# A change to a kernel

A Trainium2 kernel in raw Bass. Each change is traced through the code before it is run; then its result is given, and at the end why.

## The inputs

From the reference program:

~~~python
D_MODEL = 1024
BATCH = 1
SEQ = 256
DEPTH = 1
MOBA_HEADS = 8
MOBA_HEAD_DIM = 64
MOBA_BLOCK = 256
MOBA_TOPK = 3
MOBA_QCHUNK = 64
SWA_Q_HEADS = 8
SWA_KV_HEADS = 2
SWA_HEAD_DIM = 64
SWA_WINDOW = 128
SWA_BLOCK = 128
MEM_HEADS = 4
MEM_HEAD_DIM = 128
MEM_LEN = 256
NUM_BUCKETS = 32
MAX_EXACT = NUM_BUCKETS // 2
REL_MAX_DISTANCE = 128
N_SELF_HEADS = MOBA_HEADS + SWA_Q_HEADS
FFN_HIDDEN = 2816
CONV_WIDTH = 3
RMS_EPS = 1e-6
MOBA_W = MOBA_HEADS * MOBA_HEAD_DIM
SWA_QW = SWA_Q_HEADS * SWA_HEAD_DIM
SWA_KVW = SWA_KV_HEADS * SWA_HEAD_DIM
MEM_W = MEM_HEADS * MEM_HEAD_DIM
IN_SPLITS = (MOBA_W, MOBA_W, MOBA_W, SWA_QW, SWA_KVW, SWA_KVW, MEM_W, D_MODEL, D_MODEL, D_MODEL)
IN_WIDTH = 3 * MOBA_W + SWA_QW + 2 * SWA_KVW + MEM_W + 3 * D_MODEL
DEPTH_2 = 2
CTX_LEN = 256
GRID_W = 64
N_HEADS = 8
HEAD_DIM = 64
V_DIM = 2 * HEAD_DIM
QK_W = N_HEADS * 2 * HEAD_DIM
ATTN_WIDTH = N_HEADS * V_DIM
N_FGROUPS = 4
FGROUP_DIM = 128
FOURIER_WIDTH = N_FGROUPS * FGROUP_DIM
def setup_inputs(seed=0):
    out = dict(first_inputs(seed))
    for name, value in second_inputs(seed + 1).items():
        if name != "x":
            out[name + "_2"] = value
    return out
def setup_inputs(seed=0):
    import zlib
    import numpy as np
    out = dict(_drawn_inputs(seed))
    spreads = {}
    factors = {'ffn_conv_b': 3.426,
     'b_mod_2': 7.388,
     'b_gate_2': 27.836,
     'lam_params_2': 8.0,
     'subln_g_2': 5.131}
    for name, (base, spread) in spreads.items():
        noise = np.random.default_rng([zlib.crc32(name.encode()), seed]).standard_normal(out[name].shape)
        drawn = base * np.exp(spread * noise) if base else spread * noise
        out[name] = __import__('jax').numpy.asarray(drawn.astype(out[name].dtype))
    for name, factor in factors.items():
        out[name] = (out[name] * factor).astype(out[name].dtype)
    return out
~~~

## The kernel

This version passes the check below. Parts that the changes do not touch are left out, as marked.

~~~python
import math
from contextlib import ExitStack
import numpy as np
import concourse.bass as bass
from concourse import mybir
P = 128
D = 1024
KD = D // P
S = 256
T = 2 * S
F = 2816
KF = F // P
# ... lines 13 to 15 left out
MOD_TILES = N_MOD * KD
MOD_PAIRS = MOD_TILES // 2
PAIR_STEPS = 2 * KD + 2
BLK = 256
# ... lines 20 to 22 left out
T_LAG, O_LAG = 3, 4
HANK = 3 * P
CTX, LAT = 0, 1
# ... lines 26 to 34 left out
COL = {}
# ... lines 36 to 65 left out
        at = C_DFT + 2 * HALF * tt
# ... lines 67 to 85 left out
        self.total, self.before = {}, {}
    def add(self, step, **counts):
        self.before[step] = dict(self.total)
        for k, n in counts.items():
            self.total[k] = self.total.get(k, 0) + n
    def at(self, step, key):
        return self.before[step].get(key, 0)
class Gemm:
    def __init__(self, plan, name, src, blocks, per, kt, cols, gpb, banks, mod=0, mod_bodies=None, acc=0, whole=False,
                 shift=None, token_major=False, counted=True, uses=1, late=None, ring=2):
        self.token_major = token_major
        self.late = late
        self.name, self.src, self.kt, self.cols = name, src, kt, cols
        self.per, self.bodies, self.gpb, self.banks = per, blocks // per, gpb, banks
        self.blocks, self.ring = blocks, ring
        self.first = plan.total.get("blk", 0)
        self.raw0 = [plan.total.get(f"raw{n}", 0) for n in range(4)]
        self.g0 = plan.total.get("grp", 0)
        self.mod = mod
        self.mod_bodies = (range(self.bodies) if mod_bodies is None else mod_bodies) if mod else range(0)
        self.first_pair = plan.total.get("pair_mod", 0)
        self.first_step = plan.total.get("mod_steps", 0)
        self.skipped = mod * self.mod_bodies.start
        self.shift, self.shift_halves = shift if shift else (None, 0)
        self.n_pairs = mod * len(self.mod_bodies) - (1 if shift and mod == 2 else 0)
# ... lines 111 to 114 left out
        counts = {f"b{b}": self.bodies * uses for b in banks if counted}
# ... lines 116 to 124 left out
        plan.add(name, blk=blocks, grp=blocks * gpb, **counts)
        self.use0 = {b: plan.at(name, f"b{b}") for b in banks}
    def pairs(self, i, back=0):
        if isinstance(i, int) and i - back not in self.mod_bodies:
            return []
        n = self.mod - (1 if isinstance(i, int) and self.mod == 2 and self.shift and i == self.bodies - 1 else 0)
        return [tuple(i * (self.mod * by) + (first + (m - self.skipped - self.mod * back) * by)
                      for first, by in ((self.first_pair, 1), (self.first_step, PAIR_STEPS)))
                for m in range(n)]
    def done(self, i, n):
        return self.g0 + self.gpb * self.per * i + n
    def half(self, t, block):
        if self.cols == P:
            a, b = (0, DOWN_HALF) if t == 0 else (DOWN_HALF, self.kt)
            return block[:, a * P:b * P].rearrange("p (k n) -> p k n", n=P)
        return block[:, 0:self.kt * BLK].rearrange("p (k n) -> p k n", n=BLK)[:, :, t * P:(t + 1) * P]
    def raw_slot(self, i, c):
        if self.ring == 4:
# ... lines 143 to 146 left out
    def loaded(self, i, c):
        i, c = i + c // self.per, c % self.per
        n = self.raw_slot(i, c)
        if self.ring == 4:
            return n, self.raw0[n] + (i if self.per == 4 else (i * self.per + c) // 4) + 1
        return n, self.raw0[n] + i * (self.per // 2) + c // 2 + 1
    def freed(self, i, c, t):
        return self.done(i, self.gpb * c + (self.gpb if self.token_major else t + 1))
    def parts(self, i, c, t):
        return i * (2 * self.per) + (2 * (self.first + c) + t + 1)
    def taken(self, i, bank):
        return self.use0[bank] + i + 1
def make_plan(a):
    plan, gemms = Plan(), {}
    def gemm(name, src, blocks, per=2, kt=KD, cols=BLK, gpb=2, banks=(0, 1, 2, 3), **kinds):
        gemms[name] = Gemm(plan, name, src, blocks, per, kt, cols, gpb, banks, **kinds)
    def norm(name, kind, summed=False, halves=1):
        plan.add(name, sq=0 if summed else KD, sums=1 if summed else KD, diag=1, bc=1, xn=KD * halves, b4=1, **kind)
    def late_norm(name, passes=KD, halves=2):
        plan.add(name, sums=1, diag=1, bc=1, xn=KD * halves, b4=1, u=passes,
                 early=KD, free=KD - 1, scaled=2)
        return {"late": name}
    TO_U, TO_X = {"u": KD}, {"upd": KD}
    def cols(w, first):
        return lambda j: w[:, bass.ds(j * BLK + first, BLK)].rearrange("(k p) n -> p k n", p=P)
    def pairs(w):
        return lambda j, c: w[:, bass.ds(j * BLK + c * F, BLK)].rearrange("(k p) n -> p k n", p=P)
    def down(w):
        return lambda j, c: w[c * DOWN_KT * P:(c + 1) * DOWN_KT * P, bass.ds(j * P, P)] \
            .rearrange("(k p) n -> p k n", p=P)
    w_in, w_kv = a["w_in"][0], a["w_mem_kv"][0]
    plan.add("boot_mem", b6=1)
    plan.add("n_mem", u=KD)
    gemm("k_me", cols(w_kv, 0), 2)
    plan.add("boot_x", b4=2, b5=1, b6=1, b7=1)
    plan.add("n_mix", diag=1, bc=1, xn=KD, u=KD)
    gemm("v_me", cols(w_kv, 512), 2, gpb=1, banks=(0, 2), token_major=True)
    gemm("qk_mb", cols(w_in, 0), 4, mod=1)
    plan.add("boot_rest", b4=4, b5=4)
    gemm("v_mb", cols(w_in, 1024), 2, gpb=1, banks=(0, 2), mod=1, token_major=True)
    gemm("q_sw", cols(w_in, 1536), 2, mod=1)
    gemm("kv_sw", cols(w_in, 2048), 1, per=1, banks=(0, 1))
# ... lines 189 to 195 stand in the diff
    norm("n_mix_post", TO_X, summed=True)
    norm("n_ffn", TO_U)
    gemm("up1", pairs(a["w_ffn_up"][0]), 22)
    plan.add("mod_00", turn=1, b7=1)
    gemm("down1", down(a["w_ffn_down"][0]), 16, per=4, kt=DOWN_KT, cols=P, banks=(0, 1), acc=2, ring=4)
    plan.add("ctx_norm", diag=1, bc=1, xn=KD, u=KD)
    norm("n_ffn_post", TO_X, summed=True)
    for l in range(LAYERS):
        last = l == LAYERS - 1
        w = a["w_in_2"][l]
        halves = 1 if last else 2
        if l == 0:
            norm("n0_0", TO_U)
            first = {}
        else:
            first = late_norm(f"n0_{l}")
        gemm(f"up_{l}0", pairs(a["ffn_w_in_2"][l, 0]), 22, mod=1 if last else 2, mod_bodies=range(1, 11), banks=(0, 1), **first)
        plan.add(f"mod_{l}1", turn=1, b7=1)
        gemm(f"down_{l}0", down(a["ffn_w_out_2"][l, 0]), 16, per=4, kt=DOWN_KT, cols=P, banks=(0, 1),
             mod=1, acc=2, whole=True, shift=(f"n1_{l}", halves))
        first = late_norm(f"n1_{l}", passes=2 * KD // halves)
        gemm(f"q_{l}", cols(w, 0), 4, **first)
        gemm(f"k_{l}", cols(w, 1024), 4, mod=1 if last else 0)
        gemm(f"f_{l}", cols(w, 3072), 2, gpb=halves, banks=(0, 2) if last else (0, 1, 2, 3),
             mod=1 if last else 0, token_major=True)
# ... lines 221 to 223 left out
        gemm(f"four_out_{l}", cols(a["w_four_out_2"][l], 0), 4, kt=4, banks=(4, 5), uses=2)
# ... lines 225 to 227 left out
        plan.add(f"att_{l}", b3=units, unit=units, o=KD)
        gemm(f"attn_out_{l}", cols(a["w_attn_out_2"][l], 0), 4, mod=0 if last else 1, counted=False)
        plan.add(f"mod_{l}2", turn=1, b7=1)
        gemm(f"w_o_{l}", cols(a["w_o_2"][l], 0), 4, acc=4, whole=True, shift=(f"n2_{l}", halves))
        first = late_norm(f"n2_{l}", halves=halves)
        gemm(f"up_{l}1", pairs(a["ffn_w_in_2"][l, 1]), 22, mod=0 if last else 1, mod_bodies=range(1, 11),
# ... lines 234 to 236 left out
        gemm(f"down_{l}1", down(a["ffn_w_out_2"][l, 1]), 16, per=4, kt=DOWN_KT, cols=P, banks=(0, 1),
             mod=0 if last else 2, acc=2, whole=not last, shift=None if last else (f"n0_{l + 1}", 2),
             ring=4 if last else 2)
# ... lines 240 to 242 left out
    for l in range(LAYERS):
        for i, step in enumerate((f"up_{l - 1}1" if l else "gates1_2", f"up_{l}0", f"attn_out_{l}")):
            assert gemms[step].first_pair + gemms[step].n_pairs >= MOD_PAIRS * l + MOD_PAIRS // 3 * (i + 1)
    for st in gemms.values():
        n = st.n_pairs
        assert n <= 2 or st.first_pair // MOD_PAIRS == (st.first_pair + n - 1) // MOD_PAIRS
    return plan, gemms
def two_blocks(nc, a, out):
    f32, f32r = mybir.dt.float32, mybir.dt.float32r
    ACT, ALU, AX = mybir.ActivationFunctionType, mybir.AluOpType, mybir.AxisListType
    plan, gemms = make_plan(a)
    stream = list(gemms.values())
    scratch = nc.dram_tensor("bias_tables", (2, 8, 512), f32, kind="Internal").ap()
    ctx = ExitStack()
    with ctx:
        def sb(name, shape, dt=f32, on=ctx):
            return on.enter_context(nc.sbuf_tensor(name, shape, dt))
# ... lines 260 to 262 left out
        w_hi = [sb(f"w_hi{n}", [P, 2048], f32r) for n in range(2)]
        w_lo = [sb(f"w_lo{n}", [P, 2048], f32r) for n in range(2)]
# ... lines 265 to 276 left out
        mod = sb("mod", [P, MOD_TILES, 2])
# ... lines 278 to 307 left out
        branch = tok[:, :, :, :].rearrange("p a b n -> p (a b n)").rearrange("p (j t) -> p j t", t=S)
# ... lines 309 to 331 left out
        o1_hi = sb("o1_hi", [P, 12, S], f32r, on=a1)
        o1_lo = sb("o1_lo", [P, 12, S], f32r, on=a1)
# ... lines 334 to 374 left out
        bank = [ctx.enter_context(nc.psum_tensor(f"bank{b}", [P, 512], f32)) for b in range(8)]
# ... lines 376 to 382 left out
        def load_block(queue, st, i, c):
# ... lines 384 to 392 left out
            slot = raw_of(st, n)[:, 0:st.kt * st.cols].rearrange("p (k n) -> p k n", k=st.kt)
            queue.dma_start(slot, src).then_inc(raw_ready[n], 16)
# ... lines 395 to 409 left out
        lo_ready = sem("lo_ready")
# ... lines 411 to 413 left out
        group_done = sem("group_done")
        taken = [sem(f"taken{b}") for b in range(8)]
# ... lines 416 to 468 left out
        o_ready = sem("o_ready")
# ... lines 470 to 480 left out
        UNITS1 = [("moba", h) for h in range(8)] + [("swa", h) for h in range(8)] + [("mem", h) for h in range(4)]
# ... lines 482 to 579 left out
        def _(sp):
# ... lines 581 to 593 left out
            def body(st, i):
                ring_before = st is not stream[0] and stream[stream.index(st) - 1].ring == 4
                for c in range(st.per):
# ... lines 597 to 599 left out
                    if not act_loads(st) or isinstance(i, int) and i * st.per + c < 3:
                        if not (isinstance(s, int) and s < 1):
                            sp.wait_ge(lo_ready, s)
# ... lines 603 to 656 left out
        def _(pool):
            def low_half(st, i, c, t):
                slot = (st.first + c) % 2
                block = raw_of(st, st.raw_slot(i, c))
                pool.wait_ge(hi_ready, st.parts(i, c, t))
                pool.tensor_tensor(st.half(t, w_lo[slot]), st.half(t, block), st.half(t, w_hi[slot]).bitcast(f32),
                                   ALU.subtract).then_inc(lo_ready, 1)
# ... lines 664 to 678 left out
            for st in stream:
# ... lines 680 to 686 left out
                elif st is stream[0]:
                    low_half(st, 0, 0, 0)
                    pool.wait_ge(lo_ready, 2)
# ... lines 690 to 700 left out
        def _(act):
            table_calls = [0]
            load_rows(act, True)
            def hi_half(st, i, c, t):
                n, _ = st.loaded(i, c)
                act.activation(st.half(t, w_hi[(st.first + c) % 2]), st.half(t, raw_of(st, n)), ACT.Copy).then_inc(hi_ready, 1)
# ... lines 707 to 709 left out
            def split(s, halves=(0, 1)):
# ... lines 711 to 716 left out
                for t in halves:
                    if s >= 2:
# ... lines 719 to 721 left out
                        act.wait_ge(group_done, old.freed(q // old.per, q % old.per, 1 if whole else t))
                    hi_half(st, 0, s - st.first, t)
            def split_two_ahead(st, i, c, final, halves=(0, 1)):
                if final and c + 2 >= st.per:
                    return split(st.first + st.per * (st.bodies - 1) + c + 2, halves)
                block_loaded(st, i, c + 2)
                for t in halves:
                    act.wait_ge(group_done, st.freed(i, c, t))
                    hi_half(st, i, c + 2, t)
                    if t == 0 and act_loads(st) and not (isinstance(i, int) and st.per * i + c + 3 >= st.blocks):
                        act.wait_ge(lo_ready, st.parts(i, c + 1, 1))
                        load_block(act, st, i, c + 3)
            def split_half(st, c, t):
                block_loaded(st, 0, c + 2)
                act.wait_ge(group_done, st.freed(0, c, t))
                hi_half(st, 0, c + 2, t)
            def gemm(name, evac=None, unrolled=False, table=None, first=None):
                st = gemms[name]
                def pick_table(i):
                    if table is not None:
                        act.wait_ge(table_set, i + (table_calls[0] + 1))
                        act.activation(table_pick[:, 0:1], eps[0:1, 0:1], table).then_inc(table_set, 1)
                def body(i, final):
                    pick_table(i)
                    for c in range(st.per):
                        evac_first = final and c == st.per - 1 or st.token_major
                        if evac is not None and evac_first:
                            evac(st, i, c)
                        split_two_ahead(st, i, c, final)
                        if evac is not None and not evac_first:
                            evac(st, i, c)
                if first is not None:
                    first(st, lambda: pick_table(0))
                start = 0 if first is None else 1
                if unrolled or st.bodies - 1 == start + 1:
                    for i in range(start, st.bodies - 1):
                        body(i, False)
                elif st.bodies - 1 > start:
                    whole = st.bodies - 1 - (1 if act_loads(st) else 0)
                    with act.Fori(start, whole) as i:
                        body(i, False)
                    if act_loads(st):
                        body(whole, False)
                body(st.bodies - 1, True)
                if table is not None:
                    table_calls[0] += st.bodies
            def rows_gemm(name, rows, halves, nxt=None, beside=None, gain=None):
# ... lines 769 to 773 left out
                def tile(i, t, final):
# ... lines 775 to 784 left out
                    if gain is not None:
                        act.activation(fin[:, at, :], src, ACT.Copy, scale=col[:, bass.ds(n + COL[gain], 1)]).then_inc(fin_ready, 1)
# ... lines 787 to 798 left out
                def body(i, final):
# ... lines 800 to 802 left out
                    for c in range(st.per):
                        for t in range(2):
                            if final and beside is not None:
                                beside(c, t)
                            done = 2 * c + t if st.per == 2 else c // 2
# ... lines 808 to 820 left out
            def copy_tiles(dst, cols):
                def evac(st, i, c):
                    for t in range(2):
                        act.wait_ge(group_done, st.done(i, 2 * c + t + 1))
                        b = 2 * c + t
                        act.activation(dst[:, bass.ds(i * 4 + b, 1), cols], bank[b][:, 0:cols.stop - cols.start]
                                       .rearrange("p (o t) -> p o t", o=1), ACT.Copy).then_inc(taken[b], 1)
                return evac
            def copy_rows(dst, first, tiles):
                per_block = tiles // 2
                def evac(st, i, c):
                    for t in range(per_block):
                        act.wait_ge(group_done, st.done(i, per_block * c + t + 1))
# ... lines 834 to 849 left out
            def hi_tiles(name, w, t0, tiles=range(KD)):
                for k in tiles:
                    act.wait_ge(xn_ready, plan.at(name, "xn") + k + 1)
                    act.activation(u_hi[:, k, t0:t0 + w], normed(k)[:, 0:w], ACT.Copy).then_inc(u_part, 1)
# ... lines 854 to 861 left out
            def late_first(name, late_tile, func, w_sums, n_sums=1, extra=None, busy=None, evac=None):
                i_mod, passes, x0, f0 = int(name[1]), late_passes(name), plan.at(name, "xn"), plan.at(name, "free")
                sc0 = plan.at(name, "scaled")
                def take(st, t):
                    act.wait_ge(group_done, st.done(0, t + 1))
                    if busy is not None:
                        act.wait_ge(hid_prod, busy)
                    act.activation(late_tile(t), bank[t][:, 0:S * len(gemm_halves(name))], ACT.Copy).then_inc(late_copied, 1)
# ... lines 870 to 876 left out
                def hi(st, n):
# ... lines 878 to 881 left out
                    else:
                        act.wait_ge(group_done, st.done(0, 2))
# ... lines 884 to 911 left out
            def late_rows(dst, cols):
                def evac(st, t):
                    act.wait_ge(group_done, st.done(0, t + 1))
                    act.activation(dst[:, t, cols], bank[t][:, 0:cols.stop - cols.start], ACT.Copy).then_inc(taken[t], 1)
                return evac
            def silu_tiles(w, base):
                def evac(st, i, c):
                    if c == 0:
                        for t in range(2):
                            act.wait_ge(group_done, st.done(i, t + 1))
# ... lines 922 to 951 left out
            gemm("k_me", copy_tiles(k_me, slice(0, S)))
# ... lines 953 to 963 left out
            gemm("qk_mb", copy_tiles(qk_mb, slice(0, S)))
# ... lines 965 to 976 left out
            gemm("q_sw", copy_tiles(q_sw, slice(0, S)))
            def kv_sw(st, i, c):
                act.wait_ge(group_done, st.done(0, 1))
                for kv in range(2):
                    for to in range(2):
                        ins = act.activation(k_sw[64 * to:64 * to + 64, kv, :], bank[0][64 * kv:64 * kv + 64, 0:S], ACT.Copy)
                ins.then_inc(taken[0], 1)
                act.wait_ge(group_done, st.done(0, 2))
                values = bank[1][:, 0:2 * P].rearrange("p (t n) -> p t n", t=2)
                act.activation(v_sw[:, 0, :, :], values, ACT.Copy)
                act.activation(v_sw[:, 1, :, 0:64], values[:, :, 64:P], ACT.Copy)
                act.activation(v_sw[:, 1, :, 64:P], values[:, :, 0:64], ACT.Copy).then_inc(taken[1], 1)
            gemm("kv_sw", kv_sw)
            gemm("q_me", copy_tiles(q_me, slice(0, S)))
            bias_rows(1)
            def exp1(n):
                kind, h = UNITS1[n]
# ... lines 994 to 1003 left out
                ins.then_inc(taken[SCORE1[n % 4]], 1)
            def copy_pt1(n):
                act.wait_ge(pt_done, n + 1)
                if n >= 2:
                    act.wait_ge(o_done, n - 1)
                act.activation(p_t[:, n % 2, :, :], bank[2 + n % 2][:, :].rearrange("p (k q) -> p k q", k=2), ACT.Copy) \
                   .then_inc(taken[2 + n % 2], 1)
            def out_hi1(n):
                rows, tile = out_place(n)
                act.wait_ge(o_done, n + 1)
                act.activation(o1_hi[rows, tile, :], bank[4 + n % 2][rows, 0:S], ACT.Copy).then_inc(o_part, 1)
            for n in range(len(UNITS1) + O_LAG + 1):
                if n >= O_LAG + 1:
                    out_hi1(n - O_LAG - 1)
                if T_LAG <= n < len(UNITS1) + T_LAG:
# ... lines 1019 to 1025 stand in the diff
                    for t in range(2):
                        b = 2 * c + t
                        act.wait_ge(group_done, st.done(i, b + 1))
                        kw = {} if bias is None else {"bias": col[:, bass.ds(i * 4 + (b + bias), 1)]}
                        act.activation(bank[b][:, 0:w], bank[b][:, 0:w], ACT.Sigmoid, **kw).then_inc(gate_ready, 1)
                return evac
            for n in range(3):
                gemm(f"gates1_{n}", gates(S))
            rows_gemm("w_out", y, [LAT])
            mean_root("n_mix_post", S, 1)
            squares("n_ffn", lambda k: x[:, k, S:T], lambda k: [(updated, k + 1)])
            mean_root("n_ffn", S, KD)
            hi_tiles("n_ffn", S, S)
            def conv_tiles(st, i, c):
                for t in range(2):
                    act.wait_ge(group_done, st.done(i, 2 * c + t + 1))
# ... lines 1042 to 1054 left out
            def context_rows(c, t):
                for k in range(4 * c + 2 * t, 4 * c + 2 * t + 2 if c < 2 else 0):
                    act.wait_ge(xn_ready, plan.at("ctx_norm", "xn") + k + 1)
                    act.activation(u_hi[:, k, 0:S], normed(k)[:, 0:S], ACT.Identity, bias=mod[:, k, CTX:CTX + 1]).then_inc(u_part, 1)
# ... lines 1059 to 1062 left out
            for k in range(KD):
                act.wait_ge(xn_ready, plan.at("n0_0", "xn") + k + 1)
                act.activation(u_hi[:, k, S:T], normed(k)[:, 0:S], ACT.Identity, bias=mod[:, k, LAT:LAT + 1]).then_inc(u_part, 1)
            def layer(l):
# ... lines 1067 to 1076 left out
                gemm(f"k_{l}", copy_tiles(k2, slice(0, T)))
                gemm(f"f_{l}", copy_rows(f2, 2 * q_h[0], 2 * len(q_h)))
                slots = v_slots(l)
                def values(st, i, c):
                    for t in range(4):
                        _, n, step = slots[(2 * i + c) * 4 + t]
                        if n is not None and step == 0:
# ... lines 1084 to 1086 left out
                            act.activation(full[:, :, 0:HALF], waves, ACT.Copy)
                            act.activation(full[:, 0, HALF:S], waves[:, 0, HALF - 2:0:-1], ACT.Copy)
                            act.activation(full[:, 1, HALF:S], waves[:, 1, HALF - 2:0:-1], ACT.Copy, scale=-1.0).then_inc(taken[5], 1)
                        if t % 2 == 1:
                            b = 2 * c + t // 2
                            act.wait_ge(group_done, st.done(i, b + 1))
                            at = (2 * i + c) * BLK
                            act.activation(v2[:, at // P:at // P + 2, t - 1:t + 1, :],
                                           bank[b][:, :].rearrange("p (t h n) -> p h t n", t=2, h=2), ACT.Copy) \
# ... lines 1096 to 1099 left out
                U = len(UNITS1) + u0
# ... lines 1101 to 1112 left out
                def take_tile(name, i, c, t):
                    st, j = gemms[name], 4 * i + 2 * c + t
                    act.wait_ge(group_done, st.done(i, 2 * c + t + 1))
                    b_gate = 2 * KD * l + j
                    src = bank[4 + t][:, 0:wm]
                    if name == f"four_out_{l}":
                        act.activation(fourier(j)[:, span(m_h)], src, ACT.Copy).then_inc(taken[4 + t], 1)
# ... lines 1120 to 1125 left out
                def refill(name, i, c, t):
                    old = gemms[name]
                    for st, j, d, half in refilled(name, i, c, t):
                        block_loaded(st, j, d)
                        act.wait_ge(group_done, old.freed(i, c, t))
                        hi_half(st, j, d, half)
                def copy_pt(n):
                    h, half, qb = units[n]
                    kt = 4 if half == LAT else 2
# ... lines 1135 to 1137 left out
                    act.activation(a_t[:, n % 4, 0:kt, :], bank[3][:, 0:kt * P].rearrange("p (k q) -> p k q", k=kt), ACT.Copy) \
# ... lines 1139 to 1187 left out
        def _(dve):
# ... lines 1189 to 1332 left out
            def shift_products(name):
# ... lines 1334 to 1336 left out
                slot, count = after.loaded(0, 0)
                dve.wait_ge(raw_ready[slot], 16 * count)
# ... lines 1339 to 1341 left out
            def gemm(name, evac=None, unrolled=False, first=None):
                st = gemms[name]
                if evac is None and not st.mod:
                    return
                def body(i, **final):
                    for pair, step in st.pairs(i):
                        mod_pair(st, pair, step)
                    if evac is not None:
                        evac(st, i, **final)
                if first is not None:
                    first(st)
                start = 0 if first is None else 1
                if unrolled or st.bodies <= 2:
                    for i in range(start, st.bodies):
                        body(i)
                else:
                    with dve.Fori(start, st.bodies) as i:
                        body(i)
# ... lines 1360 to 1411 left out
            def take_columns(done, first, n, b):
                dve.wait_ge(boot_done, done)
# ... lines 1414 to 1422 left out
            dve.tensor_tensor(st0.half(1, w_lo[0]), st0.half(1, raw[0]), st0.half(1, w_hi[0]).bitcast(f32), ALU.subtract) \
               .then_inc(lo_ready, 1)
# ... lines 1425 to 1486 left out
            def out1(n):
                rows, tile = out_place(n)
                dve.wait_ge(o_part, n + 1)
                dve.tensor_tensor(o1_lo[rows, tile, :], bank[4 + n % 2][rows, 0:S], o1_hi[rows, tile, :].bitcast(f32), ALU.subtract) \
                   .then_inc(o_ready, 1)
            n_units = len(UNITS1)
# ... lines 1493 to 1508 left out
            def copy_y(per):
                def tile(st, i, t, final):
                    dve.wait_ge(group_done, st.done(i, per * (t + 1)))
# ... lines 1512 to 1543 left out
            def modulation(l, i):
# ... lines 1545 to 1547 left out
                b0, g0 = COL[f"b_mod{l}"] + i * n, COL["norm_g"] + (3 * l + i) * KD
# ... lines 1549 to 1556 left out
            def ffn(name, base, w):
                def body(st, i):
                    dve.wait_ge(hid_ready, i * 2 + (base + 1))
                    for t in range(2):
                        dve.wait_ge(group_done, st.done(i, 3 + t))
# ... lines 1562 to 1575 left out
            def residual(i_mod, halves, per, nxt=None):
                def tile(st, i, t, final):
                    dve.wait_ge(group_done, st.done(i, per(t)))
# ... lines 1579 to 1609 left out
            def layer(l):
# ... lines 1611 to 1684 left out
                def head_lo(h):
                    dve.wait_ge(head_part, KD * l + h + 1)
                    dve.scalar_tensor_tensor(o2_lo[:, h, span(q_h)], bank[3][:, 0:wq], sub_g[:, l:l + 1],
                                             o2_hi[:, h, span(q_h)].bitcast(f32), ALU.mult, ALU.subtract).then_inc(o_ready, 1)
# ... lines 1689 to 1701 left out
                dve.wait_ge(o_ready, o0 + KD)
                def merge(st, i):
                    for b in range(4):
# ... lines 1705 to 1707 left out
                        dve.wait_ge(group_done, st.done(i, b + 1))
# ... lines 1709 to 1734 left out
        def _(pe):
# ... lines 1736 to 1739 left out
            def three(dst, hi, lo, m_hi, m_lo, first, final, swap=False):
                for n, (w, m) in enumerate(((hi, m_hi), (hi, m_lo), (lo, m_hi))):
                    s, v = (m, w) if swap else (w, m)
                    ins = pe.matmul(dst, s, v, start=first and n == 0, stop=final and n == 2)
                return ins
# ... lines 1745 to 1764 left out
            def gemm(name, block_of, ready=None, unrolled=False, late=None, final=None):
                st = gemms[name]
                def body(i, ready=None, begin=0):
                    for c in range(begin, st.per):
                        slot = (st.first + c) % 2
                        if ready is not None and c == begin:
                            block_of(st, i, c, slot, ready)
                        else:
                            block_of(st, i, c, slot)
                if late is not None:
                    late(st)
                    if st.late is not None:
                        body(0, ready, 1)
                    body(1)
                    if st.bodies > 2:
                        with pe.Fori(2, st.bodies) as i:
                            body(i)
                elif (st.shift or final is not None) and st.bodies > 2:
                    with pe.Fori(0, st.bodies - 1) as i:
                        body(i)
                    if final is not None:
                        final()
                    body(st.bodies - 1)
                elif unrolled or st.bodies == 1:
                    for i in range(st.bodies):
                        body(i, ready if i == 0 else None)
                elif ready is not None:
                    body(0, ready)
                    with pe.Fori(1, st.bodies) as i:
                        body(i)
                else:
                    with pe.Fori(0, st.bodies) as i:
                        body(i)
            def claim_tile(st, i, b):
                pe.wait_ge(taken[b], i + st.use0[b]) if st.use0[b] > 0 or not isinstance(i, int) else None
            def features(m_hi, m_lo, width, after=None, claim=claim_tile):
                def block_of(st, i, c, slot, ready=None):
# ... lines 1802 to 1805 left out
                    if ready is not None:
                        pe.wait_ge(lo_ready, st.parts(i, c, 1))
                        for t in range(2):
                            claim(st, i, 2 * c + t)
                        for k in range(st.kt):
# ... lines 1811 to 1816 left out
                            for t in range(2):
# ... lines 1818 to 1820 left out
                                if k == st.kt - 1:
                                    ins.then_inc(group_done, 1)
                        return
                    for t in range(2):
                        pe.wait_ge(lo_ready, st.parts(i, c, t))
# ... lines 1826 to 1828 left out
                        ins.then_inc(group_done, 1)
# ... lines 1830 to 1846 left out
            def token_rows(t0, tiles, after=None):
                def block_of(st, i, c, slot):
                    pe.wait_ge(lo_ready, st.parts(i, c, 1))
                    for t in range(tiles):
# ... lines 1851 to 1858 left out
                        if t % 2 == 1:
                            ins.then_inc(group_done, 1)
# ... lines 1861 to 1863 left out
            def down_strips(h_hi, h_lo, w, base):
                def block_of(st, i, c, slot):
# ... lines 1866 to 1869 left out
                    for k in range(DOWN_KT):
                        if k in (0, DOWN_HALF):
                            pe.wait_ge(lo_ready, st.parts(i, c, k // DOWN_HALF))
# ... lines 1873 to 1876 left out
                        if k in (DOWN_HALF - 1, DOWN_KT - 1):
                            ins.then_inc(group_done, 1)
# ... lines 1879 to 1881 left out
            def column_sums(name, w, summed=True, tiles=range(KD)):
                if tiles.start == 0:
                    claim(name, 4)
                if not summed:
                    parts = [sq[:, k, :] for k in range(KD)]
                elif name in LATE:
                    parts = [root[:, 0, 0:w]]
                else:
                    parts = [root[:, 0, 0:w], xn[:, 1, 0:w]]
# ... lines 1891 to 1911 left out
            def late_block(name, cols, width, claim_of, after):
                e0 = plan.at(name, "early")
                def emit(st):
                    slot = st.first % 2
                    pe.wait_ge(lo_ready, st.parts(0, 0, 1))
                    for b in range(2):
                        claim_of(st, 0, b)
                    for k in range(KD):
# ... lines 1920 to 1925 left out
                        for b in range(2):
                            w = slice(k * BLK + b * P, k * BLK + (b + 1) * P)
                            ins = pe.matmul(bank[b][:, 0:width], w_hi[slot][:, w], u_lo[:, k, cols], start=False, stop=k == KD - 1)
                            if k == KD - 1:
                                ins.then_inc(group_done, 1)
# ... lines 1931 to 1954 left out
            mem_cols, x_cols = slice(0, S), slice(S, T)
# ... lines 1956 to 1972 left out
            def beside_memory(m):
                if m == 0:
                    spread("n_mix", S)
                if m == 1:
# ... lines 1977 to 1979 left out
                    for t, n in enumerate(n_rows[1:]):
# ... lines 1981 to 2008 left out
            def kv_sw(st, i, c, slot):
                pe.wait_ge(lo_ready, st.parts(0, 0, 1))
                claim_tile(st, 0, 0)
                for k in range(KD):
                    at = slice(k * BLK, k * BLK + P)
                    ins = three(bank[0][:, 0:S], w_hi[slot][:, at], w_lo[slot][:, at], u_hi[:, k, x_cols], u_lo[:, k, x_cols],
                                k == 0, k == KD - 1)
                ins.then_inc(group_done, 1)
                claim_tile(st, 0, 1)
                for t in range(2):
                    cols = slice(S + t * P, S + (t + 1) * P)
                    for k in range(KD):
                        at = slice(k * BLK + P, (k + 1) * BLK)
                        ins = three(bank[1][:, t * P:(t + 1) * P], w_hi[slot][:, at], w_lo[slot][:, at],
                                    u_hi[:, k, cols], u_lo[:, k, cols], k == 0, k == KD - 1, swap=True)
                ins.then_inc(group_done, 1)
            gemm("kv_sw", kv_sw)
            gemm("q_me", features(*u_of(x_cols), S))
            def scores1(pair):
                for n in pair:
                    kind, h = UNITS1[n]
# ... lines 2030 to 2040 left out
                for qb in (1, 0):
                    for n in pair:
                        kind, h = UNITS1[n]
                        if kind == "moba":
                            r = slice(64 * (h % 2), 64 * (h % 2) + 64)
                            q, k = qk_mb[r, h // 2, :], qk_mb[r, 4 + h // 2, :]
                        elif kind == "swa":
                            r = slice(64 * (h % 2), 64 * (h % 2) + 64)
# ... lines 2049 to 2055 left out
            def transposes1(n):
# ... lines 2057 to 2059 left out
                for kt in range(2):
                    for qb in range(2):
                        ins = pe.transpose(bank[b][:, kt * S + qb * P:kt * S + (qb + 1) * P],
                                           probs[:, n % 2, (1 - qb) * S + kt * P:(1 - qb) * S + (kt + 1) * P], ident)
                ins.then_inc(pt_done, 1)
            def outputs1(n):
                kind, h = UNITS1[n]
                b = 4 + n % 2
                pe.wait_ge(taken[2 + n % 2], plan.at("att1", f"b{2 + n % 2}") + n // 2 + 1)
                if n >= 2:
                    pe.wait_ge(o_ready, n - 1)
                else:
                    claim("att1", b)
                for kt in range(2):
                    if kind == "moba":
                        v = v_mb[:, kt, (h // 2) * P:(h // 2 + 1) * P]
                    elif kind == "swa":
                        v = v_sw[:, (h // 4 + h) % 2, kt, :]
                    else:
                        v = v_me[:, kt, h * P:(h + 1) * P]
                    ins = pe.matmul(bank[b][:, 0:S], v, p_t[:, n % 2, kt, :], start=kt == 0, stop=kt == 1)
                ins.then_inc(o_done, 1)
            for name, b in (("q_me", 0), ("q_me", 1), ("q_me", 2), ("q_me", 3)):
                pe.wait_ge(taken[b], gemms[name].taken(0, b))
# ... lines 2084 to 2089 stand in the diff
                if T_LAG <= n < n_units + T_LAG:
# ... lines 2091 to 2097 stand in the diff
            for n in range(2):
                gemm(f"gates1_{n}", features(*u_of(x_cols), S))
            gemm("gates1_2", features(*u_of(x_cols), S, claim=merge_tile(0)), unrolled=True)
            pe.wait_ge(merged_ready, 6)
            def merged_tile(n0):
                return lambda k, part: pe.wait_ge(merged_ready, n0 + k + 1)
            gemm("w_out", features(lambda k: o1_hi[:, k, :], lambda k: o1_lo[:, k, :], S), merged_tile(0))
            column_sums("n_mix_post", S)
            spread("n_mix_post", S)
            column_sums("n_ffn", S, False)
            spread("n_ffn", S)
            gemm("up1", features(*u_of(x_cols), S), u_tile("n_ffn"))
            modulate(0, 0)
            gemm("down1", down_strips(hid1_hi, hid1_lo, S, 0), final=lambda: spread("ctx_norm", S))
            pe.wait_ge(u_ready, plan.at("ctx_norm", "u") + KD)
            def halves_apart(st):
                def terms(c, t, k, cols):
                    slot = (st.first + c) % 2
                    at = slice(k * BLK + t * P, k * BLK + (t + 1) * P)
                    return three(bank[2 * c + t][:, cols], w_hi[slot][:, at], w_lo[slot][:, at], u_hi[:, k, cols], u_lo[:, k, cols],
                                 k == 0, k == KD - 1)
                def latent(c, k):
                    for t in range(2):
                        ins = terms(c, t, k, slice(S, T))
                        if k == KD - 1:
                            ins.then_inc(group_done, 1)
                for c in range(2):
                    for t in range(2):
                        pe.wait_ge(lo_ready, st.parts(0, c, t))
                        hidden_tile(KF)(st, 0, 2 * c + t)
                        for k in range(KD):
                            terms(c, t, k, slice(0, S))
# ... lines 2130 to 2149 left out
            def layer(l):
                both, q_h, m_h = [CTX, LAT], halves_of(l, "q"), halves_of(l, "merge")
                wq, wm = S * len(q_h), S * len(m_h)
                all_cols = slice(0, T)
# ... lines 2154 to 2172 left out
                def channels(n):
# ... lines 2174 to 2178 left out
                    for s, c in enumerate((C_DC, C_DS)):
# ... lines 2180 to 2182 left out
                def after_value_tile(m):
                    if m == 0:
                        for name in (f"k_{l}", f"f_{l}"):
                            st = gemms[name]
# ... lines 2187 to 2196 left out
                U, o0 = n_units + u0, n_units + plan.at(f"att_{l}", "o")
# ... lines 2198 to 2208 left out
                def scores(n):
# ... lines 2210 to 2212 left out
                    for c in range(2):
                        claim_scores(n, c)
                        r = slice(64 * c, 64 * c + 64)
                        ins = pe.matmul(bank[score_bank(n, c)][:, 0:nk], q2[r, h, at:at + P], k2[r, h, 0:nk], start=True, stop=True)
                    ins.then_inc(score_ready, 1)
                def piece(name, i, c, t, k0):
                    st, b = gemms[name], 4 + t
                    slot = (st.first + 2 * i + c) % 2
                    if k0 == 0:
                        pe.wait_ge(lo_ready, st.parts(i, c, t))
                        pe.wait_ge(taken[b], st.use0[b] + 2 * i + c)
                    m_hi, m_lo = (yf_hi, yf_lo) if name == f"four_out_{l}" else (u_hi, u_lo)
                    for k in (k0, k0 + 1):
                        at = slice(k * BLK + t * P, k * BLK + (t + 1) * P)
                        ins = three(bank[b][:, 0:wm], w_hi[slot][:, at], w_lo[slot][:, at], m_hi[:, k, m_cols], m_lo[:, k, m_cols],
                                    k == 0, k == st.kt - 1)
                    if k0 == st.kt - 2:
                        ins.then_inc(group_done, 1)
                def transposes(n):
                    h, half, qb = units[n]
                    kt = 4 if half == LAT else 2
                    pe.wait_ge(prob_ready, U + n + 1)
                    claim(f"att_{l}", 3, n)
                    for g in range(KD):
                        if back_step(l, g) == n + 2:
                            pe.wait_ge(o_ready, o0 + g + 1)
# ... lines 2239 to 2242 left out
                def outputs(n):
                    h, half, qb = units[n]
                    kt = 4 if half == LAT else 2
                    b = 6 + n % 2
                    pe.wait_ge(taken[3], plan.at(f"att_{l}", "b3") + n + 1)
# ... lines 2248 to 2254 left out
                def back(h):
                    own = [n for n, u in enumerate(units) if u[0] == h]
                    pe.wait_ge(out_taken, u0 + own[-1] + 1)
                    pe.wait_ge(taken[3], plan.at(f"att_{l}", "b3") + min(back_step(l, h) - 2, len(units)))
# ... lines 2259 to 2277 left out
                def head_ready(k, part):
                    if part == 0:
# ... lines 2280 to 2282 left out
                        pe.wait_ge(o_ready, o0 + k + 1)
# ... lines 2284 to 2338 left out
~~~

## The check

Each version is built for the chip and then run in the instruction-level simulator with its race detector on. The run must end, and the outputs must be finite and agree with the reference within bounds. A version can fail by a data race, a semaphore race, a deadlock, NaN or inf, wrong values, a read of memory that it has not written, or a refusal by the build. The simulator fills memory that was never written with NaN and refuses most reads of bytes that still belong to an earlier tile.

## Change 1, to the kernel above

~~~diff
--- before.py
+++ after.py
@@ -189,7 +189,9 @@
     gemm("q_me", cols(w_in, 2304), 2, mod=1)
     plan.add("att1", b0=5, b1=5, b6=5, b7=5, b2=10, b3=10)
     for n, w in enumerate(("w_branch_moba", "w_branch_swa", "w_branch_mem")):
-        gemm(f"branch{n}", cols(a[w][0], 0), 4, kt=4, mod=1 if n > 0 else 0, mod_bodies=range(1), ring=4)
+        gemm(f"branch{n}", cols(a[w][0], 0), 4, kt=4, mod=1 if n > 0 else 0, mod_bodies=range(1), ring=4, counted=n > 0)
+        if n == 0:
+            plan.add("branch0_banks", b0=1, b1=1, b2=1, b3=1)
     for n in range(3):
         gemm(f"gates1_{n}", cols(w_in, 2816 + n * D), 4, mod=1, mod_bodies=range(2 if n < 2 else 1), counted=n < 2)
     gemm("w_out", cols(a["w_out"][0], 0), 4, acc=4)
@@ -1019,7 +1021,19 @@
                     copy_pt1(n - T_LAG)
                 if n < len(UNITS1):
                     exp1(n)
-            for n in range(3):
+                if n == len(UNITS1) + T_LAG:
+                    split_two_ahead(gemms["branch0"], 0, 0, False)
+            split_two_ahead(gemms["branch0"], 0, 1, False)
+            def first_rows(i):
+                for t in range(2):
+                    act.wait_ge(group_done, gemms["branch0"].done(i, 3 + t))
+                    act.activation(branch[:, 4 * i + t:4 * i + t + 3:2, :], bank[2 * i + t][:, :].rearrange("p (c s) -> p c s", c=2), ACT.Copy) \
+                       .then_inc(taken[2 * i + t], 1)
+            first_rows(0)
+            split_two_ahead(gemms["branch0"], 1, 0, True)
+            split_two_ahead(gemms["branch0"], 1, 1, True)
+            first_rows(1)
+            for n in range(1, 3):
                 gemm(f"branch{n}", copy_tiles(branch[:, 8 * n:8 * n + 8, :], slice(0, S)))
             def gates(w, bias=None):
                 def evac(st, i, c):
@@ -2084,6 +2098,17 @@
             pe.wait_ge(hank_ready[0], 16)
             gathered_free("att1")
             n_units = len(UNITS1)
+            def first_branch_tile(i, c, t):
+                st, b = gemms["branch0"], 2 * i + t
+                slot = (st.first + c) % 2
+                pe.wait_ge(lo_ready, st.parts(i, c, t))
+                if c == 0:
+                    pe.wait_ge(taken[b], st.use0[b])
+                for k in range(st.kt):
+                    at = slice(k * BLK + t * P, k * BLK + (t + 1) * P)
+                    ins = three(bank[b][:, c * S:(c + 1) * S], w_hi[slot][:, at], w_lo[slot][:, at], o1_hi[:, k, :], o1_lo[:, k, :],
+                                k == 0, k == st.kt - 1)
+                ins.then_inc(group_done, 1)
             for n in range(n_units + O_LAG):
                 if n < n_units and n % 2 == 0:
                     scores1((n, n + 1))
@@ -2091,7 +2116,14 @@
                     transposes1(n - T_LAG)
                 if n >= O_LAG:
                     outputs1(n - O_LAG)
-            for n, units_done in enumerate((8, 16, 20)):
+                if n == n_units:
+                    pe.wait_ge(o_ready, 8)
+                if n >= n_units:
+                    first_branch_tile(0, (n - n_units) // 2, (n - n_units) % 2)
+            for c in range(2):
+                for t in range(2):
+                    first_branch_tile(1, c, t)
+            for n, units_done in ((1, 16), (2, 20)):
                 pe.wait_ge(o_ready, units_done)
                 gemm(f"branch{n}", features(lambda k, n=n: o1_hi[:, 4 * n + k, :], lambda k, n=n: o1_lo[:, 4 * n + k, :], S),
                      unrolled=True)
~~~

### Trace

1. The diff, in order.
   - Plan hunk: `branch0` becomes `counted=False`, and a plan step `branch0_banks` adds one use to each of b0 to b3.
   - ACT hunk: at n = 23 of the attention loop, `split_two_ahead(branch0, 0, 0)`. After the loop come the other three splits and `first_rows(0)` and `first_rows(1)`. These write `branch[:, 0:8, :]`, read banks 0 to 3 and increment `taken[0..3]`. The gemm loop now starts at 1.
   - PE hunk one: a new `first_branch_tile`, writing half a bank per call.
   - PE hunk two: a wait for `o_ready` 8 at n = 20, four tiles in trips n = 20 to 23, four more after the loop. The old loop drops n = 0.

2. Plan counts. `branch0` has 4 blocks with per 2, so 2 bodies. It formerly counted 2 uses for each of four banks. Now body i uses only banks 2i and 2i+1, one use each with both c halves in it, so each bank has one use. `first_rows(i)` increments `taken[2 * i + t]` once for t = 0, 1, so banks 0 to 3 get one each. Is the count placed before `branch1` fixes its `use0`? `plan.add("branch0_banks", ...)` runs in the n = 0 trip, before `branch1` is built, so `branch1.use0` is `branch0.use0` plus 1. The counts agree. `blk` and `grp` are still added unconditionally: 4 blocks, 8 groups.

3. Group numbering. `done(i, n)` is `g0 + 4 * i + n`. The PE emits (0,0,0), (0,0,1), (0,1,0), (0,1,1), then the same for i = 1, each ending in `ins.then_inc(group_done, 1)`: groups 1 to 8. `freed(i, c, t)` is `done(i, 2c+t+1)`, the same order. `scores1`, `transposes1` and `outputs1` do not touch `group_done` in their printed lines, since the latter two use `pt_done` and `o_done`. The splits therefore meet the right groups.

4. Claims of the banks. The tile waits `taken[b] >= st.use0[b]` only when c is 0. For bank 0, that total includes the five att1 uses, so every `exp1` on that bank is finished; bank 1 is the same. For banks 2 and 3 it includes ten each, so all `copy_pt1` are finished. Does the c = 1 tile lack a claim? It writes columns 256:512 of a bank that the PE itself claimed at c = 0. The only reader is `first_rows`, which waits `done(i, 3 + t)`, the c = 1 group of that t. No reader is active between, so nothing collides.

5. Written bits. The c = 1 tile begins with `start` true, which clears the bits of the whole bank. The Trainium skill's PSUM page says that this clears bits, not data, and a later group on disjoint columns overwrites its own. The c = 0 group has already had its last matmul by then, since the PE does (0,0,0), (0,0,1), (0,1,0) in order and its matmuls complete in program order. The first half therefore stands. Each output is 256 fp32 columns within one 2 KiB bank.

6. Does the interleaving deadlock? PE trip n = 20: `transposes1(17)`, `outputs1(16)`, wait `o_ready` 8, tile (0,0,0). `outputs1(16)` has already waited `o_ready >= 15`, so 8 is met. `taken[0]` and `taken[1]` need `exp1` of units at most 19, on ACT by trip 19. ACT trip 19 needs `out_hi1(14)` (PE trip 18) and `copy_pt1(16)` (PE trip 19). None needs PE trip 20.
   PE trip 21: `transposes1(18)`, `outputs1(17)`, tile (0,0,1). Trip 22: `transposes1(19)`, `outputs1(18)`, tile (0,1,0). Trip 23: `outputs1(19)`, tile (0,1,1). These need `copy_pt1(19)` on ACT trip 22 and `out_hi1(17)` also on trip 22.

7. ACT trip 23: `out_hi1(18)`, then the split, which waits for groups 1 and 2, emitted in PE trips 20 and 21. PE trips 20 to 23 need nothing from ACT beyond trip 22, apart from `lo_ready` of blocks 0 and 1. Those were split at q_me's end: `split(st.first + st.per * (st.bodies - 1) + c + 2)` with c = 0, 1. So groups 1 and 2 arrive. ACT trip 24 does `out_hi1(19)`, met by PE trip 23. No cycle.

8. The rest of body 0 and body 1. ACT splits (0,1) after groups 3 and 4, giving block 3, then runs `first_rows(0)`. PE tile (1,0,0) waits the low half of block 2, split in trip 23; (1,1,t) waits block 3. `split_two_ahead(..., 1, c, True)` has c + 2 >= 2 and calls `split(first + 2 + c + 2)`: blocks first+4 and first+5, `branch1`'s 0 and 1, as the old final body did. It waits PE groups of blocks 2 and 3, which do not depend on `first_rows(1)`. The `act_loads` branch receives the same integers i and c as the old unrolled body, so it issues the same loads; its definition is left out.

9. The order of weight buffers: does block 2 overwrite slot 0 while the PE reads it? `hi_half` for half t follows `freed(0, 0, t)`, and the low half follows `hi_ready`, hence the same group. Closed for each half.

10. Operands of the tile. `o1_hi[:, k, :]` for k 0 to 3 holds the moba heads, units 0 to 7. `out1` increments `o_ready` after writing `o1_lo`, itself after `o_part` from ACT, so `o_ready >= 8` covers both. Concurrent writes by units 16 to 19 are for mem heads, and the removed loop drew `branch2` from tiles 8 upward. No overlap with tiles 0 to 3.

11. Layout of `first_rows`. Tile j in `branch` is 4i + 2c + t. Bank 2i+t holds c = 0 then c = 1. The target `4 * i + t:4 * i + t + 3:2` names 4i+t and 4i+t+2, the two c values; for i = 1, t = 1 it is 5 and 7. The source view is [P, 2, 256], the same shape. ACT may read PSUM and write SBUF, and stepped slices are ordinary element steps. The values match the old `copy_tiles`.

12. Is the storage under `branch` still in use at the earlier time? It is a view of `tok`, whose other users are left out. `first_rows(0)` follows `out_hi1(19)` on ACT, which waited `o_done` 20, so every PE read of the attention has finished. DVE's `out1(18)` and `out1(19)` may still run, but they read banks 4, 5 and `o1_hi` and write `o1_lo`.

13. After: `branch1` body 0 claims bank 0 at `use0`, met by `first_rows(0)`; banks 2 and 3 by `first_rows(1)`. Its body 1 waits one more, from `copy_tiles`. `branch` tiles 0 to 7 reach the merge after `gate_ready`, raised by later ACT instructions on a strict FIFO queue.

14. Weighing. No fault was found. The riskiest new access is the second-half write to a bank without a claim, closed by `done(i, 3 + t)` as the only reader's wait, with the data-preserving start flag. What remains is the unseen users of `tok` and of the raw ring. The forecast is that it passes.

Verdict before the run: it passes the check (chance of passing: 86 in 100).

### Result

The version passed the check. It also gave the right result on a Trainium2 chip.

## Why change 1 passed

A near version failed with a data race:

~~~text
PsumBankConflict: PSUM bank conflict (core 0): Activation READ(bank2) and the earlier PE WRITE(bank2) both use PSUM bank 2, partitions 0-31, and nothing orders them: the earlier instruction is PE instruction #1086 and engine Activation is only synchronized with PE instructions through #1074.
Prior Instruction I-11962 :  PE Matmult out=[dt.float32@bank2_set+256:[[512, 128], [1, 256]]] in=[dt.float32r@o1_hi_set+768:[[3072, 128], [1, 256]], dt.float32r@w_lo0_set+768:[[2048, 128], [1, 128]]] start_tensor_calc=False stop_tensor_calc=True tile_size=(128, 128) tile_position=(0, 0)  update:S[group_done]++1
[cut]
~~~

From that version to this one:

~~~diff
--- before.py
+++ after.py
@@ -1025,16 +1025,13 @@
                     split_two_ahead(gemms["branch0"], 0, 0, False)
             split_two_ahead(gemms["branch0"], 0, 1, False)
-            def first_rows(i, c):
+            def first_rows(i):
                 for t in range(2):
-                    act.wait_ge(group_done, gemms["branch0"].done(i, 2 * c + t + 1))
-                    ins = act.activation(branch[:, 4 * i + 2 * c + t, :], bank[2 * i + t][:, c * S:(c + 1) * S], ACT.Copy)
-                    if c == 1:
-                        ins.then_inc(taken[2 * i + t], 1)
-            for c in range(2):
-                first_rows(0, c)
+                    act.wait_ge(group_done, gemms["branch0"].done(i, 3 + t))
+                    act.activation(branch[:, 4 * i + t:4 * i + t + 3:2, :], bank[2 * i + t][:, :].rearrange("p (c s) -> p c s", c=2), ACT.Copy) \
+                       .then_inc(taken[2 * i + t], 1)
+            first_rows(0)
             split_two_ahead(gemms["branch0"], 1, 0, True)
-            for c in range(2):
-                first_rows(1, c)
             split_two_ahead(gemms["branch0"], 1, 1, True)
+            first_rows(1)
             for n in range(1, 3):
                 gemm(f"branch{n}", copy_tiles(branch[:, 8 * n:8 * n + 8, :], slice(0, S)))
~~~

`first_branch_tile` packs two groups into one bank: c = 0 fills columns 0:256 and c = 1 fills 256:512, and only c = 0 waits on `taken`. The easiest break is an ACT read of the first half while the PE writes the second half of the same bank. The line that prevents it is `act.wait_ge(group_done, gemms["branch0"].done(i, 3 + t))`: the one read of the whole bank waits for its last group.

The near version waited for `done(i, 2 * c + t + 1)`. In body 1, `split_two_ahead(..., 1, 0, True)` likely brought ACT to group 6, instruction #1074. The c = 0 read of bank 2 needed only group 5, so it could run against tile (1,1,0). The message's Matmult fits that tile: output at +256, `o1_hi` at +768 (k = 3), and #1086 is one tile of 12 matmuls after #1074. Body 0 was sheltered there because the split with c = 1 waits for groups 3 and 4 first.

The rule is the PSUM page's: two engines on one bank and quadrant at once collide even at disjoint columns. The message states the same conflict. The data of the first half survives the second group's `start`, since that clears bits and not data.

The trace in hindsight. The forecast was right, and step 4 decided it: `first_rows` waits `done(i, 3 + t)`, the bank's c = 1 group. Step 5 rightly adds that the second `start` keeps the first half's data.

Step 9 is false in "block 2 overwrite slot 0": blocks before `branch0` number 2+2+4+2+2+1+2 = 15, so blocks 0 and 2 use slot 1; the message's `w_lo0` for c = 1 agrees. The argument stands.

Step 10 is false in "Concurrent writes by units 16 to 19": `o_ready >= 15` finishes units 0 to 14 only, so swa unit 15 may be writing too.

Steps 8, 12 and 13 rest partly on left-out lines (`act_loads`, `split`, `tok` users, the merge). The pass settles these for the simulator, and the chip's result was also right.

To carry over. When two accumulation groups are packed into halves of one PSUM bank, check that any other engine's read of either half waits for the last group written to that bank, or that the PE waits for that read before its next group in the bank, since disjoint columns do not prevent a collision.
